# A change to a kernel

A Trainium2 kernel in Tile. Each change is traced through the code before it is run; then its result is given, and at the end why.

## The inputs

From the reference program:

~~~python
D_MODEL = 1024
BATCH = 1
SEQ = 256
DEPTH = 2
N_META = 16
MIX_WIDTH = D_MODEL
HEAD_DIM = 64
SB_WIDTH = MIX_WIDTH // 4
SB_HEADS = SB_WIDTH // HEAD_DIM
SB_BLOCK = 128
DN_WIDTH = MIX_WIDTH // 4
DN_HEADS = DN_WIDTH // HEAD_DIM
DN_CONV = 4
DN_CHUNK = 64
S5_WIDTH = MIX_WIDTH - SB_WIDTH - DN_WIDTH
S5_GROUP = 16
S5_GROUPS = S5_WIDTH // S5_GROUP
S5_STATE = 64
D_FF = ((8 * D_MODEL // 3 + 127) // 128) * 128
IN_SPLITS = (SB_WIDTH, SB_WIDTH, SB_WIDTH, 3 * DN_WIDTH, DN_WIDTH, DN_HEADS, DN_HEADS, S5_WIDTH)
IN_WIDTH = sum(IN_SPLITS)
EPS = 1e-6
kernel_name = 'hymba_sb_deltanet_s5_macaron'
_first_inputs = setup_inputs
_narrow_inputs = setup_inputs
~~~

The reference program's inputs, by name, type and shape:

~~~text
x: float32 [1, 256, 1024]
meta_tokens: float32 [16, 1024]
ffn1_norm: float32 [2, 1024]
ffn1_w_gate: float32 [2, 1024, 2816]
ffn1_w_up: float32 [2, 1024, 2816]
ffn1_w_down: float32 [2, 2816, 1024]
mix_norm: float32 [2, 1024]
w_in: float32 [2, 1024, 2312]
sb_out_norm: float32 [2, 64]
dn_conv_w: float32 [2, 4, 768]
dn_a_log: float32 [2, 4]
dn_dt_bias: float32 [2, 4]
dn_out_norm: float32 [2, 64]
s5_a_re: float32 [2, 32, 64]
s5_a_im: float32 [2, 32, 64]
s5_log_dt: float32 [2, 32]
s5_b_re: float32 [2, 32, 64, 16]
s5_b_im: float32 [2, 32, 64, 16]
s5_c_re: float32 [2, 32, 16, 64]
s5_c_im: float32 [2, 32, 16, 64]
s5_d: float32 [2, 512]
s5_w_glu: float32 [2, 512, 512]
s5_b_glu: float32 [2, 512]
s5_out_norm: float32 [2, 512]
w_out: float32 [2, 1024, 1024]
ffn2_norm: float32 [2, 1024]
ffn2_w_gate: float32 [2, 1024, 2816]
ffn2_w_up: float32 [2, 1024, 2816]
ffn2_w_down: float32 [2, 2816, 1024]
final_norm: float32 [1024]
~~~

## The kernel

This version passes the check below. Parts that the changes do not touch are left out, as marked.

~~~python
import math
from contextlib import ExitStack
from itertools import chain
import concourse.bass as bass
import concourse.tile as tile
from concourse import mybir
from concourse._compat import with_exitstack
F32 = mybir.dt.float32
F32R = mybir.dt.float32r
BF16 = mybir.dt.bfloat16
I32 = mybir.dt.int32
AF = mybir.ActivationFunctionType
# ... lines 13 to 15 left out
P = 128
NMETA = 16
SEQ = 256
T = NMETA + SEQ
TP = 288
D = 1024
NB = D // P
# ... lines 23 to 25 left out
DEPTH = 2
NQ = 16
NCH = T // 4
EPS = 1e-6
MAGIC = 12582912.0
# ... lines 31 to 45 stand in the diff
SET_LNEXP = "natural_log_exp_and_others"
SET_GELU = "gelu_apprx_tanh_and_others"
def bc(ap, axis, n):
    return ap.unsqueeze(axis).to_broadcast([*ap.shape[:axis], n, *ap.shape[axis:]])
def f32(ap):
    return ap.bitcast(F32)
class Trunk:
    def __init__(self, ctx, tc, a, out):
# ... lines 54 to 62 left out
        self.first = []
        self.since = []
# ... lines 65 to 71 stand in the diff
        self.tc.add_manual_dep(
            after, before.name,
            mybir.DependencyInfo(mybir.DependencyClass.NoSync, mybir.DependencyReason.DATA),
            reason="activation tables",
        )
    def phase(self, name):
        if name == self.set:
            return
        self.set = name
        i = self.nc.scalar.preload_act_table_set(name)
        i = getattr(i, "ins", i)
        for p in self.since:
            self.order(i, p)
        if not self.since and self.load_ins is not None:
            self.order(i, self.load_ins)
        self.since = []
        self.load_ins = i
    def act(self, out, in_, func, **k):
        i = self.nc.scalar.activation(out, in_, func, **k)
        i = getattr(i, "ins", i)
        if self.load_ins is not None:
            self.order(i, self.load_ins)
        self.since.append(i)
    def rsqrt(self, out, x, **k):
        self.act(out, x, AF.Ln, **k)
        self.act(out, out, AF.Exp, scale=-0.5)
    def newton(self, r, x, t, n=1, bias=0.0):
        V = self.nc.vector
        V.scalar_tensor_tensor(t, x, n * bias, r, op0=ALU.add, op1=ALU.mult)
        V.scalar_tensor_tensor(t, t, -0.5 / n, r, op0=ALU.mult, op1=ALU.mult)
        i = V.scalar_tensor_tensor(r, t, 1.5, r, op0=ALU.add, op1=ALU.mult)
        self.last_root = getattr(i, "ins", i)
    def weights(self, src, kn, cols, tiles=None):
# ... lines 105 to 108 left out
        for s, c0, c1 in src if isinstance(src, list) else [(src, 0, cols)]:
            nc.sync.dma_start(view(r)[:, :, c0:c1], s.rearrange("(k p) f -> p k f", p=P))
# ... lines 111 to 113 left out
        e = nc.gpsimd if self.nw in self.on_pool else nc.vector
        e.tensor_tensor(l[:, :n], r[:, :n], f32(h[:, :n]), op=ALU.subtract)
# ... lines 116 to 125 stand in the diff
        blocks = blocks or self.blocks
        nb = (cols + P - 1) // P
        ps = [self.psum(tags[i % len(tags)], "proj") for i in range(nb)]
        for k0 in blocks:
            rows = slice(k0 * P, k0 * P + 512)
            s = [(w[rows], c0, c1) for w, c0, c1 in src] if isinstance(src, list) else src[rows]
            h, l = self.first.pop() if self.first else self.weights(s, 4, cols)
# ... lines 133 to 148 left out
    def start(self):
        nc, c = self.nc, self.const
        V, G = nc.vector, nc.gpsimd
        with self.tc.tile_pool(name="mk", bufs=1) as t:
# ... lines 153 to 155 left out
            self.ident = c.tile([P, P], F32, name="ident")
            V.tensor_tensor(self.ident, J, I, op=ALU.is_equal)
            self.eps = c.tile([P, 1], F32, name="eps")
# ... lines 159 to 167 left out
    def masks(self, t):
        nc, c = self.nc, self.const
        V, G, PE = nc.vector, nc.gpsimd, nc.tensor
        mk = lambda nm, sh=[P, P], d=F32: c.tile(sh, d, name=nm)
        tmp = lambda nm, d=F32: t.tile([P, 4, P], d, tag=nm, name=f"mk{nm}")
# ... lines 173 to 175 left out
        G.iota(J, [[0, P]], base=0, channel_multiplier=1)
        G.iota(I, [[1, P]], base=0, channel_multiplier=0)
# ... lines 178 to 180 left out
        V.tensor_tensor(self.triI, J, I, op=ALU.is_le)
        V.tensor_tensor(self.sl, J, I, op=ALU.is_gt)
        V.tensor_tensor(self.nsufI, J, I, op=ALU.is_ge)
        V.tensor_scalar(self.nsufI, self.nsufI, -1.0, None, op0=ALU.mult)
        su = ft[:, 0]
        V.tensor_tensor(su, J, I, op=ALU.is_lt)
# ... lines 187 to 191 left out
        self.bd8, self.bd64 = EQ[3], EQ[6]
# ... lines 193 to 207 left out
        V.tensor_tensor(self.triBD, self.triI, EQ[5], op=ALU.mult)
        V.tensor_tensor(self.slBD, self.sl, EQ[5], op=ALU.mult)
        yield
        self.negl = mk("negl", [P, P], BF16)
        V.tensor_scalar(self.negl, self.sl, NEG, None, op0=ALU.mult)
# ... lines 213 to 224 left out
        G.iota(ii, [[1, NCH]], base=0, channel_multiplier=0)
# ... lines 226 to 264 left out
        self.dng = g("dn_out_norm", pat="p (l b) -> p l b", l=DEPTH)
# ... lines 266 to 268 left out
    def finish_params(self, t, sel):
        nc, a, c = self.nc, self.a, self.const
        V, PE = nc.vector, nc.tensor
# ... lines 272 to 282 left out
        pv = p[:, :16].rearrange("p (i l h) -> p i l h", i=2, l=DEPTH)
# ... lines 284 to 289 left out
    def load_x(self):
        nc = self.nc
        self.xT = self.res.tile([P, NB, T], F32, name="xT")
        self.xh = self.res.tile([P, NB, T], F32R, name="xh")
        self.xl = self.res.tile([P, NB, T], F32R, name="xl")
        with self.tc.tile_pool(name="xin", bufs=1, reuse_waits="tile") as xp:
# ... lines 296 to 306 left out
            for b in range(NB):
                p = self.psum("abcd"[b // 2], "ptx")
                for i in range(3):
                    t, t0, n = ts[b // 4, i]
# ... lines 311 to 313 left out
    def norm_begin(self, name, l):
        self.gt = self.gain[name][:, l]
        self.acc = None
    def split(self, x, b, t0=0):
        g, h = self.gt[:, b:b + 1], self.xh[:, b, t0:]
        self.nc.scalar.activation(h, x, AF.Copy, scale=g)
        self.nc.vector.scalar_tensor_tensor(self.xl[:, b, t0:], x, g, f32(h), op0=ALU.mult, op1=ALU.subtract)
    def square(self, b, late, t0=0, pool=None):
        nc = self.nc
        sq = (pool or self.small).tile([P, T], F32, tag="sq", name="sq", bufs=4 if pool else 2)
        nc.scalar.activation(sq[:, t0:], self.xT[:, b, t0:], AF.Square)
        if self.acc is None:
            self.acc = sq
        else:
            acc = self.small.tile([P, T], F32, tag="acc", name="acc", bufs=2)
            e = nc.vector if late else nc.gpsimd
# ... lines 330 to 336 stand in the diff
        PE = self.nc.tensor
        p = self.psum(tag, "pms")
        PE.matmul(p[:, t0:T], self.ones, acc[:, t0:T], start=True, stop=True)
        self.rsqrt(out[:, t0:], p[:, t0:T], scale=1.0 / n, bias=self.eps)
        t = self.small.tile([P, T], F32, tag="nt", name="nt", bufs=1)
        self.newton(out[:, t0:], p[:, t0:T], t[:, t0:], n, EPS)
    def norm_end(self, t0=0):
# ... lines 344 to 350 stand in the diff
            self.phase(SET_SILU)
    def ffn(self, which, l, nxt):
        nc, a = self.nc, self.a
        V, G, PE = nc.vector, nc.gpsimd, nc.tensor
        last = nxt is None
        wg, wu, wd = (a[f"{which}_w_{n}"][l] for n in ("gate", "up", "down"))
        t0 = NMETA if last else 0
        N = T - t0
        self.norm_end(t0)
        R = self.R[:, t0:]
        with ExitStack() as es:
# ... lines 362 to 369 left out
            for c in range(F // 256):
                cs = slice(c * 256, c * 256 + 256)
# ... lines 372 to 412 left out
    def tokens_out(self, tmp):
# ... lines 414 to 418 left out
        for half in range(2):
            for i in range(2):
                p = self.psum("c", "pxt")
                for bb in range(4):
                    b = half * 4 + bb
                    t0 = NMETA + i * P
# ... lines 425 to 427 left out
    def down_last(self, wd, hh, hl, tmp):
        nc = self.nc
        V, G, A, PE = nc.vector, nc.gpsimd, nc.scalar, nc.tensor
# ... lines 431 to 477 left out
        V = self.nc.vector
# ... lines 479 to 482 left out
        V.tensor_scalar(k, k, MAGIC, None, op0=ALU.subtract)
# ... lines 484 to 490 left out
        V.tensor_scalar(k, k, 127.0, 8388608.0, op0=ALU.add, op1=ALU.mult)
        V.tensor_copy(ki, k)
        V.tensor_tensor(o, pl, ki.bitcast(F32), op=ALU.mult)
    def s5_alloc(self):
        c, G = self.const, self.nc.gpsimd
        self.W1 = [c.tile([P, NQ, P], F32, name=f"W1{i}") for i in range(2)]
        self.W2 = [c.tile([P, NQ, 4, 2, 16], F32, name=f"W2{i}") for i in range(2)]
# ... lines 498 to 500 left out
        self.cs = c.tile([P, NQ, NCH], F32, name="cs")
        self.sn = c.tile([P, NQ, NCH], F32, name="sn")
        self.dec = c.tile([P, NQ, NCH], F32, name="dec")
        self.quarter = c.tile([P, 1], F32, name="quarter")
        G.memset(self.quarter, 1.5707964)
    def s5_tables(self, l, tmp):
        nc, a = self.nc, self.a
        V, G, PE = nc.vector, nc.gpsimd, nc.tensor
# ... lines 509 to 535 left out
        t, t2, q4 = small("t"), small("t2"), small("q4")
        r = frac(small("r"), f, t)
        rc = small("rc")
        V.tensor_scalar(q4, r, 0.25, None, op0=ALU.add)
# ... lines 540 to 546 left out
        V.tensor_scalar(ex, ex, 1.0, None, op0=ALU.subtract)
        xc, po = small("xc"), small("po")
# ... lines 549 to 559 left out
        V.tensor_scalar(e1, em, 1.0, None, op0=ALU.add)
# ... lines 561 to 598 left out
        V.tensor_scalar(q4, r, 4.0, None, op0=ALU.mult)
        frac(r4, q4, t)
        V.tensor_scalar(byrow(r4h), pairs(r4), 6144.0, 6144.0, op0=ALU.add, op1=ALU.subtract)
# ... lines 602 to 628 left out
        t3 = scratch("t3", [P, NQ, 16])
# ... lines 630 to 638 left out
        for o, src in enumerate((a["s5_c_re"][l], a["s5_c_im"][l])):
# ... lines 640 to 645 left out
            pv = p.rearrange("p (q g c) -> p q g c", g=2, c=16)
# ... lines 647 to 676 left out
        for b in range(2):
# ... lines 678 to 697 left out
            for h in range(2):
# ... lines 699 to 708 left out
                pv = p[:32, :256].rearrange("p (q k c) -> p (q k) c", k=4, c=16)
                for g in range(2):
                    V.tensor_scalar(rv[:, :, g], pv, (self.triI[:32, 15:16], self.sl[:32, 15:16])[g], None, op0=ALU.mult)
                V.tensor_tensor(R0[:, :, 0:32], R0[:, :, 0:32], Dd, op=ALU.add)
                for j in range(4):
                    r = 32 * (3 - j)
                    nc.scalar.copy(self.M0[r:r + 32, hs, 32 * j:], R0[:, :, :P - 32 * j])
# ... lines 716 to 757 stand in the diff
        for b in range(4):
            q = 4 * b + r
# ... lines 760 to 770 stand in the diff
        return self.tmp.tile([P, TP], F32, tag="dc", name=nm, bufs=6)
    def cv(self, nm):
        return self.tmp.tile([P, TP], F32, tag="cv", name=nm, bufs=3)
    def m1024(self, nm):
        return self.tmp.tile([P, 1024], F32, tag="m", name=nm, bufs=1)
# ... lines 776 to 778 left out
    def dn_products(self, rhs, t, tt, tag):
        V, PE = self.nc.vector, self.nc.tensor
        kn = self.kn
# ... lines 782 to 794 left out
    def dn_gates(self, l, qkv, ba):
        nc, tmp = self.nc, self.tmp
        V, G, A, PE = nc.vector, nc.gpsimd, nc.scalar, nc.tensor
        psum = lambda nm: self.psum("d", nm)
        tl = self.dn_tile
# ... lines 800 to 804 left out
        for c in range(2):
            PE.transpose(pg[:, 8 * c:8 * c + 8], ba[:8, P * c:P * c + P], self.ident[:8, :8])
        sel = self.ident[:8, :8].rearrange("k (x h) -> k h x", x=2)
        for h in range(4):
            PE.matmul(pg[32 * h:32 * h + 32, 16:18], ba[:8, 256:288], sel[:, h, :], start=True, stop=True)
        pgv = pg[:, :16].rearrange("p (c x h) -> p c x h", c=2, x=2)
        b8 = lambda t: t[:, 0:8].rearrange("p (c h) -> p c h", c=2)
        V.tensor_copy(b8(bet), pgv[:, :, 0, :])
        V.tensor_copy(bet[:, 8:9], pg[:, 16:17])
# ... lines 814 to 825 stand in the diff
        for par in range(2):
            s = slice(4 * par, 4 * par + 4)
            V.tensor_tensor(gs[:, s].rearrange("p (c b) i -> p c b i", c=2), bc(bc(self.sl, 1, 2), 1, 2), bc(gv[:, par], 3, P), op=ALU.mult)
            pd = psum("pdc")
            PE.matmul(pd, self.identb, bc(self.negl, 1, 4), start=True, stop=False)
# ... lines 831 to 836 stand in the diff
        PE.matmul(pc[:, 9:17], self.sl, g[:, 0:8], start=True, stop=True)
        PE.matmul(pc[:, 17:25], self.ones, g[:, 0:8], start=True, stop=True)
        ex = tl([P, 25], "ex")
        self.act(ex, pc[:, 0:25], AF.Exp)
        self.eg, self.egl, self.el = ex[:, 0:9], ex[:, 9:17], ex[:, 17:25]
        self.beg = tl([P, 9], "beg")
        V.scalar_tensor_tensor(self.beg, bet[:, :9], -1.0, self.eg, op0=ALU.mult, op1=ALU.mult)
        gst, Et = tl([P, P], "gst"), tl([P, 32], "Et")
        V.tensor_scalar(gst, self.slBD, g[:, 8:9], None, op0=ALU.mult)
        pd = psum("pdt")
        PE.matmul(pd[:, 0:32], gst, self.triIc, start=True, stop=True)
# ... lines 848 to 868 stand in the diff
        psum = lambda nm: self.psum("d", nm)
        tl, c288, LT, TTf = self.dn_tile, self.c288, self.LT, self.TTf
        quad = [slice(32 * q, 32 * q + 32) for q in range(4)]
        t9 = lambda nm: c288(nm).rearrange("p (u i) -> p u i", i=32)
        fl = lambda t: t.rearrange("p u i -> p (u i)")
        L32 = tl([P, 9, 32], "L32")
        for q, s in enumerate(quad):
# ... lines 876 to 878 left out
        V.tensor_tensor(L8, L32, bc(self.m8c, 1, 9), op=ALU.mult)
# ... lines 880 to 886 left out
        p2 = psum("pl8t")
# ... lines 888 to 893 left out
        for k in range(2):
            G.tensor_tensor(Lm[k], L32, bc(self.lev[k], 1, 9), op=ALU.mult)
        TT8, t8 = tl([P, 9, 8], "TT8"), tl([P, 9, 8], "t8")
        G.tensor_copy(TT8, bc(self.id8, 1, 9))
        for j in range(7):
            G.tensor_tensor(t8[:, :, j + 1:], Lb[:, :, j + 1:, j], TT8[:, :, j:j + 1].to_broadcast([P, 9, 7 - j]), op=ALU.mult)
            G.tensor_tensor(TT8[:, :, j + 1:], TT8[:, :, j + 1:], t8[:, :, j + 1:], op=ALU.subtract)
        TT32, T32 = t9("TT32"), t9("T32")
# ... lines 902 to 907 stand in the diff
                for s in quad:
# ... lines 909 to 914 stand in the diff
                    PE.matmul(py[s, u * 32:u * 32 + 32], TT32[s, u, :], X[s, u, :], start=True, stop=True)
            Tn, TT32 = t9("T32"), t9("TT32")
# ... lines 917 to 922 stand in the diff
        for u in range(8):
            for s, e in pr:
                PE.matmul(px[e, u * 32:u * 32 + 32], LT[s, u, e], T32[s, u, :], start=True, stop=True)
        t8x32 = lambda i: self.kb[:, i:i + 256].rearrange("p (u i) -> p u i", i=32)
        X = t8x32(0)
        for i, (s, e) in enumerate(pr):
            (V.tensor_copy if i else A.copy)(fl(X[e]), px[e, :256])
        T64 = t8x32(256)[:64]
        G.tensor_copy(T64[0:32], T32[0:32, 0:8])
# ... lines 932 to 937 stand in the diff
        for u in range(8):
            for s, e in pr:
                PE.matmul(py[s, u * 32:u * 32 + 32], X[e, u, :], TT32[e, u, :], start=True, stop=True)
        V.tensor_scalar(fl(T64[32:64]), py[32:64, 256:512], -1.0, None, op0=ALU.mult)
        for i, (s, e) in enumerate(pr):
            if i:
# ... lines 944 to 949 stand in the diff
        for u in range(8):
            PE.matmul(px[hi, u * 32:u * 32 + 32], LT[lo, u, hi], T64[:, u, :], start=True, stop=True)
        A.copy(X[hi, :, 0:32], px[hi, :256].rearrange("p (u i) -> p u i", i=32))
        px = psum("px4")
# ... lines 954 to 965 stand in the diff
        psum = lambda nm: self.psum("d", nm)
        tl, hsl, kn, TTf = self.dn_tile, self.hsl, self.kn, self.TTf
# ... lines 968 to 970 left out
        pn = self.psum("b", "pn")
        for b in range(2):
            sq = self.cv("sq")
            A.activation(sq, qkv[:, b, :], AF.Square)
            for c in range(2):
                PE.matmul(pn[:, 4 * c + 2 * b:4 * c + 2 * b + 2], sq[:, c * P:c * P + P], self.bd64[:, 0::64], start=True, stop=True)
            for x in range(2):
                PE.matmul(pn[quad[2 * b + x], 8:9], sq[:, 256:288], self.bd64[:, 64 * x:64 * x + 1], start=True, stop=True)
# ... lines 979 to 986 stand in the diff
            for b in range(2):
                PE.transpose(pv[:, b * P:b * P + P], qkv[:, 4 + b, c * P:c * P + P], self.ident)
                PE.transpose(pv[:, 256 + b * P:256 + b * P + P], kn[:, b, c * P:c * P + P], self.ident)
            v, k = tl([P, 4, 64], "vb", 2), tl([P, 4, 64], "kg", 2)
            pvv = pv.rearrange("p (h d) -> p h d", d=64)
            V.tensor_tensor(v, pvv[:, 0:4], bc(bet[:, 4 * c:4 * c + 4], 2, 64), op=ALU.mult)
            V.tensor_tensor(k, pvv[:, 4:8], bc(egl[:, 4 * c:4 * c + 4], 2, 64), op=ALU.mult)
            vb.append(v)
            kg.append(k)
        pv = self.psum("b", "pvt")
        for h in range(4):
# ... lines 998 to 1003 stand in the diff
        v4 = lambda t: t.rearrange("p (h d) -> p h d", d=64)
        S = None
        for c in range(2):
            ts = slice(c * P, c * P + P)
            r = vb[c]
            if c:
                t = r = v4(ds[:, 0:256])
                for par in range(2):
                    pk = psum("pk")
                    hs = hsl(par)
                    for b in range(2):
                        PE.matmul(pk[:, b * 64:b * 64 + 64], kn[hs, b, ts], S[hs, b, :], start=True, stop=True)
                        PE.matmul(pk[:, 128 + b * 64:128 + b * 64 + 64], qn[hs, b, ts], S[hs, b, :], start=True, stop=True)
                    pkv = pk[:, :256].rearrange("p (x h d) -> p x h d", x=2, d=64)
                    s = slice(4 * c + par, 4 * c + 4, 2)
# ... lines 1019 to 1029 stand in the diff
            for h in range(4):
                PE.matmul(pS[:, 256 + h * 64:256 + h * 64 + 64], AT[:, unit(c, h), :], v[:, h, :], start=True, stop=True)
            Sn = qf[:, 1408 + 128 * c:1536 + 128 * c].rearrange("p (b d) -> p b d", d=64)
            if c == 0:
                A.copy(Sn.rearrange("p b d -> p (b d)"), pS[:, :128])
                A.copy(o[:, 0:4].rearrange("p h d -> p (h d)"), pS[:, 256:])
            else:
                for h in range(4):
                    V.scalar_tensor_tensor(Sn[hsl(h), h // 2, :], S[hsl(h), h // 2, :], el[hsl(h), 4 + h:5 + h],
# ... lines 1039 to 1044 stand in the diff
            PE.matmul(pk[q, 0:64], kn[hsl(h), h // 2, 256:288], S[hsl(h), h // 2, :], start=True, stop=True)
            PE.matmul(pk[q, 64:128], qn[hsl(h), h // 2, 256:288], S[hsl(h), h // 2, :], start=True, stop=True)
# ... lines 1047 to 1059 stand in the diff
        A.activation(sq, o, AF.Square)
        R = self.dn_tile([P, 9], "oR")
        V.tensor_reduce(R, sq, axis=AX.X, op=ALU.add)
        V.scalar_tensor_tensor(R, R, 1.0 / 64, self.eq, op0=ALU.mult, op1=ALU.add)
        r, t = self.dn_tile([P, 9], "or"), self.dn_tile([P, 9], "ot")
        self.rsqrt(r, R)
        self.newton(r, R, t)
        V.tensor_tensor(o, o, bc(r, 2, 64), op=ALU.mult)
    def dn_out(self, zg, g, slot):
        nc = self.nc
        V, G, A, PE = nc.vector, nc.gpsimd, nc.scalar, nc.tensor
        o, hsl = self.o, self.hsl
        od = self.dn_tile([P, 2, 64], "od")
        G.tensor_copy(od, bc(o[:, 8], 1, 2))
        for b in range(2):
            po = self.psum("d", "po")
            for c in range(2):
                PE.transpose(po[:, c * P:c * P + P], o[:, 4 * c + 2 * b:4 * c + 2 * b + 2].rearrange("p h d -> p (h d)"), self.ident)
            PE.transpose(po[:, 256:256 + P], od.rearrange("p x d -> p (x d)"), self.ident)
            y = self.c288("dy")[:, :T]
            V.tensor_tensor(y[:, :256], po[:, :256], zg[:, b, :256], op=ALU.mult)
            for h in (2 * b, 2 * b + 1):
                V.tensor_tensor(y[hsl(h), 256:T], po[hsl(h), 256 + 32 * h:256 + 32 * h + 16], zg[hsl(h), b, 256:T], op=ALU.mult)
            A.activation(self.xh[:, slot + b, :], y, AF.Copy, scale=g)
            V.scalar_tensor_tensor(self.xl[:, slot + b, :], y, g, f32(self.xh[:, slot + b, :]), op0=ALU.mult, op1=ALU.subtract)
    def sb(self, l, q, k, v, slot):
        nc, tmp = self.nc, self.tmp
        V, G, A, PE = nc.vector, nc.gpsimd, nc.scalar, nc.tensor
        psum = lambda nm: self.psum("c", nm)
# ... lines 1089 to 1105 stand in the diff
                PE.matmul(pz[:, c0:c0 + n], self.identb, self.negs[:, :n], start=False, stop=True, **skip)
            PE.matmul(pz[:16, 416:432], k[hs, b, 256:272], q[hs, b, 256:272], start=False, stop=True, **skip)
            e = ef[:, (h % 4) * 432:(h % 4) * 432 + 432]
            self.act(e, pz[:, :432], AF.Abs)
            self.act(e, e, AF.Exp, scale=-1.0)
            self.act(e, e, AF.Ln, bias=1.0)
            V.scalar_tensor_tensor(e, pz[:, :432], 0.0, e, op0=ALU.max, op1=ALU.add)
            Z[h] = pz, e
        def weights(h):
            pz, e = Z[h]
            PE.matmul(pz[:, 0:432], self.nsufI, e, start=False, stop=False, **skip)
            PE.matmul(pz[:, 128:272], self.nones, e[:, 272:416], start=False, stop=False, **skip)
# ... lines 1118 to 1124 stand in the diff
                PE.matmul(p[:, 128:272], vt[1][:, h, :], W[h][:, 272:416], start=False, stop=False)
# ... lines 1126 to 1132 stand in the diff
            V.scalar_tensor_tensor(y, po[:, :T], self.sbg[:, l], r, op0=ALU.mult, op1=ALU.mult)
# ... lines 1134 to 1141 stand in the diff
        gh, gl = self.xh[:, 4:8], self.xl[:, 4:8]
        th, rs = (self.s5_tile(nm).rearrange("p o b c -> p o (b c)") for nm in ("th", "rs"))
        tokens = lambda t: t.rearrange("p (t c) -> p c t", t=4)
        inner = lambda t: t.rearrange("p (c t) -> p c t", t=4)
        for b in range(4):
            A.activation(gh[:, b, :], gy[:, b, :], AF.Copy)
            V.tensor_tensor(gl[:, b, :], gy[:, b, :], f32(gh[:, b, :]), op=ALU.subtract)
        for c in range(2):
            ps = [self.psum("a", "pglu") for _ in range(2)]
            h, lo = self.weights(self.a["s5_w_glu"][l][:, c * 256:c * 256 + 256], 4, 256)
            for j in range(2):
                for kk in range(4):
                    self.mm3(ps[j][:, :T], h[:, kk, j * P:j * P + P], lo[:, kk, j * P:j * P + P],
                             gh[:, kk, :], gl[:, kk, :], kk == 0, kk == 3)
            for j in range(2):
                b = 2 * c + j
# ... lines 1158 to 1163 stand in the diff
            V.scalar_tensor_tensor(inner(gl[:, b, :]), tokens(gy[:, b, :]), g, inner(f32(gh[:, b, :])), op0=ALU.mult, op1=ALU.subtract)
        acc = rs[:, 0]
        for b in range(4):
            s = self.cv("gsq")[:, :T] if b else acc
# ... lines 1168 to 1175 stand in the diff
        for j, p in enumerate(ps):
            w = min(P, cols - j * P)
            for k in range(NB):
                self.mm3(p[:w, :T], h[:, k, j * P:j * P + w], l[:, k, j * P:j * P + w],
                         self.xh[:, k, :], self.xl[:, k, :], k == 0, k == NB - 1)
        return ps
    def mixer(self, l, nxt):
        nc, a = self.nc, self.a
# ... lines 1184 to 1191 stand in the diff
        with ExitStack() as es:
            self.tmp = tmp = es.enter_context(self.tc.tile_pool(name="mix", bufs=1, reuse_waits="tile"))
            qkv = tmp.tile([P, 6, TP], F32, name="qkv")
            G.memset(qkv[:, :, T:], 0.0)
            ba = tmp.tile([8, TP], F32, name="ba")
            G.memset(ba[:, T:], 0.0)
            def conv(b):
                src = w_in[:, 768 + b * P:768 + b * P + P]
                if b == 2:
                    p, pb = self.unit([(src, 0, P), (w_in[:, 1792:1800], P, P + 8)], P + 8, "ab")
                    V.tensor_tensor(ba[:, :T], pb[:8, :T], R[:8], op=ALU.mult)
                else:
                    p, = self.unit(src, P)
                pad, y = self.cv("pad"), qkv[:, b, :T]
                G.memset(pad[:, 0:3], 0.0)
                V.tensor_tensor(pad[:, 3:3 + T], p[:, :T], R, op=ALU.mult)
# ... lines 1208 to 1271 stand in the diff
                n = sum(len(g) for g in ks)
                ps = [self.psum(tag[i % len(tag)], "proj") for i in range(2)]
                h, w = self.weights(w_out[lo * P:(lo + n) * P, d0 * P:d0 * P + 256], n, 256)
                for g in ks:
                    for j in range(2):
                        js = slice(j * P, j * P + P)
                        for k in g:
                            self.mm3(ps[j][:, :T - t0], h[:, k - lo, js], w[:, k - lo, js],
                                     self.xh[:, k, t0:], self.xl[:, k, t0:], k == ks[0][0], k == ks[-1][-1])
                for j in range(2):
                    x_, p = self.xT[:, d0 + j, t0:], ps[j][:, :T - t0]
                    if x == "S":
                        y = self.cv("sy")[:, :T - t0]
# ... lines 1285 to 1302 stand in the diff
        self.phase(SET_LNEXP)
        self.start()
# ... lines 1305 to 1317 left out
def kernel(**inputs):
# ... lines 1319 to 1324 left out
    arrays, args = {}, {}
    for name in _INS:
        a = _np.ascontiguousarray(inputs[name])
        arrays[f"in_{name}_dram"] = a
        args[name] = nc.dram_tensor(f"in_{name}_dram", a.shape, _mybir.dt.from_np(a.dtype), kind="ExternalInput").ap()
# ... lines 1330 to 1335 left out
~~~

## The check

Each version is built for the chip and then run in the instruction-level simulator with its race detector on. The run must end, and the outputs must be finite and agree with the reference within bounds. A version can fail by a data race, a semaphore race, a deadlock, NaN or inf, wrong values, a read of memory that it has not written, or a refusal by the build. The simulator fills memory that was never written with NaN and refuses most reads of bytes that still belong to an earlier tile. Tile gives a tile its slot at its first write; tiles of one tag take their slots in the order in which the code first writes them, while other ready work may be reordered; a deadlock over slots is found when the kernel is built.

## Change 1, to the kernel above

~~~diff
--- before.py
+++ after.py
@@ -31,15 +31,10 @@
 TWO_PI = 6.283185
 NEG = -1e30
 TOK = ((0, 128), (128, 128), (256, 16))
-FIRST, SECOND, URGENT, THIRD = 4000, 1500, 0, 0
-SBP = 0
-ORD = "csrqgbmn"
-WOUT = "SnY"
-OTAG, NTAG, ZT = "d", "c", "cccd"
-HORD = (0, 1, 4, 2, 5, 3, 8, 6, 7, 9)
 SA, SB = 1, 1
-CONV, UORD, ZK = (0, 1, 4, 5), (0, 1, 2, 3), 0
-ON_POOL = (5, 7, 20, 25)
+MIX = "C2 C3 U0 g U1 g g U2 g g g U3 g Q0 p0 p1 Q1 t0 p2 p3 K0 i t1 K1 a a t2 C0 a a i C1 i t3 a a i C4 i a a i C5 l i " \
+      "y0 V0 i y1 V1 i y2 Z0 y3 Z1 v r r r r x r r x r n a r r r a S4 S6 m o S0 S2"
+ON_POOL = (5, 7, 10, 15, 20, 25)
 NBUF = (3, 2, 3)
 LO_POOL = 5
 SET_SILU = "silu_and_others"
@@ -65,7 +60,6 @@
         self.nw = 0
         self.on_pool = ()
         self.blocks = (0, 4)
-        self.behind = None
     def psum(self, tag, nm):
         return self.ps.tile([P, 512], F32, tag=tag, name=nm, bufs=2)
     def order(self, after, before):
@@ -116,10 +110,7 @@
         return view(h), view(l)
     def mm3(self, p, wh, wl, xh, xl, first, last):
         mm = self.nc.tensor.matmul
-        i = mm(p, wh, xh, start=first, stop=False)
-        if self.behind is not None:
-            self.order(getattr(i, "ins", i), self.behind)
-            self.behind = None
+        mm(p, wh, xh, start=first, stop=False)
         mm(p, wh, xl, start=False, stop=False)
         mm(p, wl, xh, start=False, stop=last)
     def project_g(self, src, cols, tags, t0=0, blocks=None):
@@ -330,7 +321,7 @@
             e.tensor_tensor(acc[:, t0:], self.acc[:, t0:], sq[:, t0:], op=ALU.add)
             self.acc = acc
     def norm_block(self, b, late, t0=0):
-        with self.tc.high_priority(URGENT):
+        with self.tc.high_priority(0):
             self.split(self.xT[:, b, t0:], b, t0)
             self.square(b, late, t0)
     def rms(self, acc, n, t0, out, tag="c"):
@@ -344,7 +335,7 @@
         if self.acc is None:
             return
         self.R = self.small.tile([P, T], F32, tag="R", name="R", bufs=1)
-        with self.tc.high_priority(URGENT):
+        with self.tc.high_priority(0):
             self.phase(SET_LNEXP)
             self.rms(self.acc, D, t0, self.R)
             self.acc = None
@@ -716,42 +707,39 @@
                 yield
     def s5_tile(self, nm):
         return self.tmp.tile([P, 2, 4, NCH], F32, tag="s5w", name=nm, bufs=2)
-    def s5(self, u):
-        nc, tmp = self.nc, self.tmp
-        V, G, A, PE = nc.vector, nc.gpsimd, nc.scalar, nc.tensor
-        tl = self.s5_tile
-        self.U = U = tmp.tile([P, 4, 4, NCH], F32, name="s5U")
-        for r in range(4):
-            for j in range(4):
-                o = U[32 * (3 - j):32 * (3 - j) + 32, r]
-                i = u[32 * r:32 * r + 32, :, j * NCH:j * NCH + NCH]
-                (V.tensor_copy if j % 2 else A.copy)(o, i)
-        self.S = []
-        for r in range(4):
-            z = tmp.tile([P, 2, 4, NCH], F32, name=f"s5z{r}")
-            cs, sn, dec = (t[:, 4 * r:4 * r + 4] for t in (self.cs, self.sn, self.dec))
-            p = []
-            for o in range(2):
-                p.append(self.psum("b", "pinc"))
-                for b in range(4):
-                    PE.matmul(p[o][:, b * NCH:(b + 1) * NCH], self.W1[o][:, 4 * b + r, :], U[:, r, b, :], start=True, stop=True)
-            pv = [t[:, :T].rearrange("p (b c) -> p b c", b=4) for t in p]
-            w, x = tl("w"), tl("x")
-            V.tensor_tensor(w[:, 0], pv[0], cs, op=ALU.mult)
-            V.scalar_tensor_tensor(x[:, 1], pv[0], -1.0, sn, op0=ALU.mult, op1=ALU.mult)
-            V.tensor_tensor(w[:, 1], pv[1], cs, op=ALU.mult)
-            V.tensor_tensor(x[:, 0], pv[1], sn, op=ALU.mult)
-            flat = lambda t: t.rearrange("p b c -> p (b c)")
-            V.tensor_tensor(z, w, x, op=ALU.add)
-            for o in range(2):
-                V.tensor_tensor_scan(flat(z[:, o]), flat(dec), flat(z[:, o]), 0.0, op0=ALU.mult, op1=ALU.add)
-            w, x = tl("w"), tl("x")
-            V.tensor_tensor(w, z, bc(cs, 1, 2), op=ALU.mult)
-            V.tensor_tensor(x, z, bc(sn, 1, 2), op=ALU.mult)
-            G.memset(z[:, :, :, 0:1], 0.0)
-            V.tensor_tensor(z[:, 0, :, 1:], w[:, 0, :, :-1], x[:, 1, :, :-1], op=ALU.subtract)
-            V.tensor_tensor(z[:, 1, :, 1:], w[:, 1, :, :-1], x[:, 0, :, :-1], op=ALU.add)
-            self.S.append(z)
+    def s5_inputs(self, u, r):
+        tmp, A, PE = self.tmp, self.nc.scalar, self.nc.tensor
+        if r == 0:
+            self.U = tmp.tile([P, 4, 4, NCH], F32, name="s5U")
+            self.S = [tmp.tile([P, 2, 4, NCH], F32, name=f"s5z{i}") for i in range(4)]
+            for k in range(4):
+                for j in range(4):
+                    o = self.U[32 * (3 - j):32 * (3 - j) + 32, k]
+                    i = u[32 * k:32 * k + 32, :, j * NCH:j * NCH + NCH]
+                    (self.nc.vector.tensor_copy if j % 2 else A.copy)(o, i)
+        for o in range(2):
+            p = self.psum("b", "pinc")
+            for b in range(4):
+                PE.matmul(p[:, b * NCH:(b + 1) * NCH], self.W1[o][:, 4 * b + r, :], self.U[:, r, b, :], start=True, stop=True)
+            A.copy(self.S[r][:, o], p[:, :T].rearrange("p (b c) -> p b c", b=4))
+    def s5_states(self, r):
+        V, G = self.nc.vector, self.nc.gpsimd
+        z, tl = self.S[r], self.s5_tile
+        cs, sn, dec = (t[:, 4 * r:4 * r + 4] for t in (self.cs, self.sn, self.dec))
+        flat = lambda t: t.rearrange("p b c -> p (b c)")
+        w, x = tl("w"), tl("x")
+        V.tensor_tensor(w, z, bc(cs, 1, 2), op=ALU.mult)
+        V.tensor_tensor(x[:, 0], z[:, 1], sn, op=ALU.mult)
+        V.scalar_tensor_tensor(flat(x[:, 1]), flat(z[:, 0]), -1.0, flat(sn), op0=ALU.mult, op1=ALU.mult)
+        V.tensor_tensor(z, w, x, op=ALU.add)
+        for o in range(2):
+            V.tensor_tensor_scan(flat(z[:, o]), flat(dec), flat(z[:, o]), 0.0, op0=ALU.mult, op1=ALU.add)
+        w, x = tl("w"), tl("x")
+        V.tensor_tensor(w, z, bc(cs, 1, 2), op=ALU.mult)
+        V.tensor_tensor(x, z, bc(sn, 1, 2), op=ALU.mult)
+        G.memset(z[:, :, :, 0:1], 0.0)
+        V.tensor_tensor(z[:, 0, :, 1:], w[:, 0, :, :-1], x[:, 1, :, :-1], op=ALU.subtract)
+        V.tensor_tensor(z[:, 1, :, 1:], w[:, 1, :, :-1], x[:, 0, :, :-1], op=ALU.add)
     def s5_outputs(self, u, r):
         PE = self.nc.tensor
         p = self.psum("b", "pY")
@@ -760,11 +748,10 @@
             po = p[:, b * NCH:(b + 1) * NCH]
             PE.matmul(po, self.M0[:, q, :], self.U[:, r, b, :], start=True, stop=False)
             for k in range(2):
-                i = PE.matmul(po, self.W2[k][:, q].rearrange("p k g c -> p (k g c)"), self.S[r][:, k, b], start=False, stop=k == 1)
+                PE.matmul(po, self.W2[k][:, q].rearrange("p k g c -> p (k g c)"), self.S[r][:, k, b], start=False, stop=k == 1)
         for t in range(4):
             o = u[32 * r:32 * r + 32, :, t * NCH:t * NCH + NCH]
             self.act(o, p[32 * t:32 * t + 32, :T].rearrange("p (b c) -> p b c", b=4), AF.Gelu_apprx_tanh)
-        return getattr(i, "ins", i)
     def dn_tile(self, sh, nm, b=1):
         return self.tmp.tile(sh, F32, tag="d_" + nm, name=nm, bufs=b)
     def c288(self, nm):
@@ -814,12 +801,23 @@
         V.tensor_tensor(b8(x), pgv[:, :, 1, :], b8(dtb), op=ALU.add)
         V.tensor_tensor(x[:, 8:9], pg[:, 17:18], dtb[:, 8:9], op=ALU.add)
         self.bet = bet
+        yield
         self.phase(SET_LNEXP)
         V.scalar_tensor_tensor(g, x, -1.0, x, op0=ALU.mult, op1=ALU.min)
         self.act(g, g, AF.Exp)
         self.act(g, g, AF.Ln, bias=1.0)
         V.scalar_tensor_tensor(g, x, 0.0, g, op0=ALU.max, op1=ALU.add)
         V.tensor_tensor(g, g, nea, op=ALU.mult)
+        self.kn, kb = tl([P, 2, TP], "kn"), tl([P, 2, TP], "kb")
+        for b in range(2):
+            k, sq = qkv[:, 2 + b, :], self.c288("sq")
+            A.activation(sq, k, AF.Square)
+            p = self.psum("c", "pn")
+            PE.matmul(p[:, :TP], self.bd64, sq, start=True, stop=True)
+            self.rsqrt(sq, p[:, :TP], bias=self.eps)
+            self.newton(sq, p[:, :TP], self.c288("knt"), 1, EPS)
+            V.tensor_tensor(self.kn[:, b, :], k, sq, op=ALU.mult)
+        yield
         self.E = tl([P, 8, P], "E")
         gs = self.m1024("gs").rearrange("p (u i) -> p u i", u=8)
         gv = g[:, 0:8].rearrange("p (c b x) -> p x c b", c=2, b=2)
@@ -831,6 +829,7 @@
             for u in range(4):
                 PE.matmul(pd[:, u * P:u * P + P], gs[:, 4 * par + u, :], self.triI, start=False, stop=u == 3)
             self.act(self.E[:, s].rearrange("p u i -> p (u i)"), pd, AF.Exp)
+            yield
         pc = psum("pc")
         PE.matmul(pc[:, 0:8], self.triI, g[:, 0:8], start=True, stop=True)
         PE.matmul(pc[:, 8:9], self.triBD, g[:, 8:9], start=True, stop=True)
@@ -848,21 +847,16 @@
         self.act(Et, pd[:, 0:32], AF.Exp)
         V.tensor_tensor(Et, Et, self.triIc, op=ALU.mult)
         self.Et = Et
-        self.kn, kb = tl([P, 2, TP], "kn"), tl([P, 2, TP], "kb")
+        yield
         for b in range(2):
-            k, sq = qkv[:, 2 + b, :], self.c288("sq")
-            A.activation(sq, k, AF.Square)
-            p = self.psum("c", "pn")
-            PE.matmul(p[:, :TP], self.bd64, sq, start=True, stop=True)
-            self.rsqrt(sq, p[:, :TP], bias=self.eps)
-            self.newton(sq, p[:, :TP], self.c288("knt"), 1, EPS)
             p = self.psum("c", "pbeta")
             PE.matmul(p[:, :TP], self.sel4[:, b, :], ba[:4], start=True, stop=True)
-            V.tensor_tensor(self.kn[:, b, :], k, sq, op=ALU.mult)
             V.tensor_tensor(kb[:, b, :], self.kn[:, b, :], p[:, :TP], op=ALU.mult)
+        yield
         self.LT, self.LTt = tl([P, 8, P], "LT"), tl([P, 32], "LTt")
         self.dn_products(kb, self.LT, self.LTt, "d")
         self.kb = kb.rearrange("p b t -> p (b t)")
+        yield
     def dn_inverse(self):
         nc = self.nc
         V, G, A, PE = nc.vector, nc.gpsimd, nc.scalar, nc.tensor
@@ -902,6 +896,7 @@
         G.tensor_tensor(TT32.rearrange("p u (b i) -> p u b i", b=4), bc(TT8, 2, 4),
                         bc(self.m8c.rearrange("p (b i) -> p b i", b=4), 1, 9), op=ALU.mult)
         V.transpose(fl(T32), fl(TT32))
+        yield
         for k in range(2):
             px = psum("px")
             for u in range(9):
@@ -909,6 +904,7 @@
                     PE.matmul(px[s, u * 32:u * 32 + 32], Lm[k][s, u, :], T32[s, u, :], start=True, stop=True)
             X = t9("X32")
             A.copy(fl(X), px[:, :TP])
+            yield
             py = psum("py")
             for u in range(9):
                 for s in quad:
@@ -917,6 +913,7 @@
             V.tensor_tensor(fl(Tn), fl(T32), py[:, :TP], op=ALU.subtract)
             V.transpose(fl(TT32), fl(Tn))
             T32 = Tn
+            yield
         self.TTt = tl([P, 32], "TTt")
         px = psum("px2")
         pr = [(slice(64 * p, 64 * p + 32), slice(64 * p + 32, 64 * p + 64)) for p in range(2)]
@@ -932,6 +929,7 @@
         for q, s in enumerate(quad):
             (A.copy if q % 2 else G.tensor_copy)(TTf[s, :, s], TT32[s, 0:8])
         G.tensor_copy(self.TTt, TT32[:, 8])
+        yield
         py = psum("py2")
         for u in range(8):
             PE.matmul(py[32:64, 256 + u * 32:256 + u * 32 + 32], TT32[32:64, u, :], X[32:64, u, :], start=True, stop=True)
@@ -944,6 +942,7 @@
                 V.tensor_scalar(TTf[s, :, e], py[s, :256].rearrange("p (u i) -> p u i", i=32), -1.0, None, op0=ALU.mult)
             else:
                 A.activation(TTf[s, :, e], py[s, :256].rearrange("p (u i) -> p u i", i=32), AF.Copy, scale=-1.0)
+        yield
         lo, hi = slice(0, 64), slice(64, 128)
         X = self.m1024("X128")[:, :512].rearrange("p (u i) -> p u i", i=64)
         px = psum("px3")
@@ -954,12 +953,14 @@
         for u in range(8):
             PE.matmul(px[hi, u * 32:u * 32 + 32], LT[32:64, u, hi], T32[32:64, u, :], start=True, stop=True)
         V.tensor_copy(X[hi, :, 32:64], px[hi, :256].rearrange("p (u i) -> p u i", i=32))
+        yield
         py = psum("py3")
         for u in range(8):
             PE.matmul(py[lo, u * 64:u * 64 + 64], X[hi, u, :], TTf[hi, u, hi], start=True, stop=True)
         pv = py.rearrange("p (u i) -> p u i", i=64)
         V.tensor_scalar(TTf[lo, 0:4, hi], pv[lo, 0:4], -1.0, None, op0=ALU.mult)
         A.activation(TTf[lo, 4:8, hi], pv[lo, 4:8], AF.Copy, scale=-1.0)
+        yield
     def dn_rest(self, qkv):
         nc = self.nc
         V, G, A, PE = nc.vector, nc.gpsimd, nc.scalar, nc.tensor
@@ -979,8 +980,10 @@
         self.eq = eq = tl([P, 9], "eq")
         V.tensor_scalar(eq, pn[:, 0:9], EPS, 64 * EPS, op0=ALU.add, op1=ALU.mult)
         qn = qkv[:, 0:2]
+        yield
         AT, ATt = self.E, self.Et
         self.dn_products(qn, AT, ATt, "b")
+        yield
         vb, kg = [], []
         for c in range(2):
             pv = self.psum("b", "pv")
@@ -998,6 +1001,7 @@
             PE.matmul(pv[32 * h:32 * h + 32, 0:64], qkv[hsl(h), 4 + h // 2, 256:288], self.ident[hsl(h), hsl(h)], start=True, stop=True)
         vbt = tl([P, 64], "vbt")
         V.tensor_scalar(vbt, pv[:, 0:64], bet[:, 8:9], None, op0=ALU.mult)
+        yield
         qf = qkv.rearrange("p b t -> p (b t)")
         self.o = o = qf[:, 576:1152].rearrange("p (u d) -> p u d", d=64)
         ds = tl([P, 512], "ds")
@@ -1019,11 +1023,13 @@
                     V.tensor_tensor(t[:, par::2], pkv[:, 0], bc(beg[:, s], 2, 64), op=ALU.mult)
                     V.tensor_tensor(o[:, s], pkv[:, 1], bc(eg[:, s], 2, 64), op=ALU.mult)
                 V.tensor_tensor(r, vb[c], t, op=ALU.add)
+                yield
             pv = psum("pvn")
             for h in range(4):
                 PE.matmul(pv[:, h * 64:h * 64 + 64], TTf[:, unit(c, h), :], r[:, h, :], start=True, stop=True)
             v = v4(qf[:, 1152:1408] if c else ds[:, 256:512])
             A.copy(v.rearrange("p h d -> p (h d)"), pv[:, :256])
+            yield
             pS = psum("pS")
             for h in range(4):
                 PE.matmul(pS[hsl(h), (h // 2) * 64:(h // 2) * 64 + 64], kg[c][:, h, :], v[:, h, :], start=True, stop=True)
@@ -1039,6 +1045,7 @@
                                            pS[hsl(h), (h // 2) * 64:(h // 2) * 64 + 64], op0=ALU.mult, op1=ALU.add)
                 V.tensor_tensor(o[:, 4:8], o[:, 4:8], pS[:, 256:].rearrange("p (h d) -> p h d", d=64), op=ALU.add)
             S = Sn
+            yield
         pk = psum("pkt")
         for h in range(4):
             q = quad[h]
@@ -1047,13 +1054,16 @@
         r, v = tl([P, 64], "rt2"), tl([P, 64], "vnt")
         V.scalar_tensor_tensor(r, pk[:, 0:64], beg[:, 8:9], vbt, op0=ALU.mult, op1=ALU.add)
         V.tensor_scalar(o[:, 8], pk[:, 64:128], eg[:, 8:9], None, op0=ALU.mult)
+        yield
         pv = psum("pvt2")
         for q in quad:
             PE.matmul(pv[q, 0:64], self.TTt[q, :], r[q, :], start=True, stop=True)
         A.copy(v, pv[:, 0:64])
+        yield
         for q in quad:
             PE.matmul(pv[q, 64:128], ATt[q, :], v[q, :], start=True, stop=True)
         V.tensor_tensor(o[:, 8], o[:, 8], pv[:, 64:128], op=ALU.add)
+        yield
     def dn_norm(self):
         V, A, o = self.nc.vector, self.nc.scalar, self.o
         sq = self.m1024("osq")[:, :576].rearrange("p (u d) -> p u d", d=64)
@@ -1089,17 +1099,19 @@
         flat = lambda t: t.rearrange("p q m -> p (q m)")
         wf, ef = flat(self.W1[0]), flat(self.W1[1])
         vt = [t.rearrange("p (h d) -> p h d", d=64) for t in (wf[:, 1728:1984], ef[:, 1728:1984], tmp.tile([P, 256], F32, name="vt"))]
-        for c, (t0, n) in enumerate(TOK):
-            pv = psum("pvs")
-            for b in range(2):
-                PE.transpose(pv[:n, b * P:b * P + P], v[:, b, t0:t0 + n], self.ident)
-            A.copy(vt[c][:n], pv[:n, :256].rearrange("p (h d) -> p h d", d=64))
+        def values():
+            for c, (t0, n) in enumerate(TOK):
+                pv = psum("pvs")
+                for b in range(2):
+                    PE.transpose(pv[:n, b * P:b * P + P], v[:, b, t0:t0 + n], self.ident)
+                A.copy(vt[c][:n], pv[:n, :256].rearrange("p (h d) -> p h d", d=64))
+        self.sb_values = values
         W = [wf[:, h * 432:h * 432 + 432] for h in range(4)]
         Z = {}
         skip = dict(skip_group_check=True)
         def scores(h):
             hs, b = slice(64 * (h % 2), 64 * (h % 2) + 64), h // 2
-            pz = self.psum(ZT[h], "pz")
+            pz = psum("pz")
             PE.matmul(pz[:, 0:272], k[hs, b, 0:128], q[hs, b, 0:272], start=True, stop=False, **skip)
             PE.matmul(pz[:, 272:416], k[hs, b, 128:256], q[hs, b, 128:272], start=False, stop=True, **skip)
             for c0, n in ((0, P), (272, P), (416, 16)):
@@ -1118,7 +1130,7 @@
             PE.matmul(pz[:, 256:432].rearrange("p (x i) -> p x i", i=16)[:, 0::9], self.nones, bc(e[:, 416:432], 1, 2), start=False, stop=True, **skip)
             self.act(W[h], pz[:, :432], AF.Exp)
         def outputs(b):
-            po = self.psum(OTAG, "pob")
+            po = self.psum("d", "pob")
             for h in (2 * b, 2 * b + 1):
                 p = po[64 * (h % 2):64 * (h % 2) + 64]
                 PE.matmul(p[:, 0:272], vt[0][:, h, :], W[h][:, 0:272], start=True, stop=False)
@@ -1126,7 +1138,7 @@
                 PE.matmul(p[:, 256:272], vt[2][:16, h, :], W[h][:16, 416:432], start=False, stop=True)
             r, y = self.cv("sbr")[:, :T], self.cv("sby")[:, :T]
             A.activation(r, po[:, :T], AF.Square)
-            pn = self.psum(NTAG, "pnb")
+            pn = psum("pnb")
             PE.matmul(pn[:, :T], self.bd64, r, start=True, stop=True)
             self.rsqrt(r, pn[:, :T], scale=1.0 / 64, bias=self.eps)
             self.newton(r, pn[:, :T], y, 64, EPS)
@@ -1134,8 +1146,10 @@
             h = self.xh[:, slot + b, :]
             A.activation(h, y, AF.Copy)
             V.tensor_tensor(self.xl[:, slot + b, :], y, f32(h), op=ALU.subtract)
-        for x in HORD:
-            (scores if x < 4 else weights if x < 8 else outputs)(x % 4)
+        for f, x in ((scores, 0), (scores, 1), (weights, 0), (scores, 2), (weights, 1), (scores, 3),
+                     (weights, 2), (weights, 3), (outputs, 0), (outputs, 1)):
+            f(x)
+            yield
     def glu(self, l, gy):
         nc = self.nc
         V, G, A = nc.vector, nc.gpsimd, nc.scalar
@@ -1158,6 +1172,8 @@
                 t = th[:, j]
                 self.act(t, ps[j][:, :T], AF.Tanh, scale=0.5, bias=self.bglu[:, l, b:b + 1])
                 V.scalar_tensor_tensor(gy[:, b, :], t, 1.0, gy[:, b, :], op0=ALU.add, op1=ALU.mult)
+            if c == 0:
+                yield
         for b in range(4):
             g = self.s5g[:, l, b:b + 1]
             A.activation(inner(gh[:, b, :]), tokens(gy[:, b, :]), AF.Copy, scale=g)
@@ -1168,8 +1184,8 @@
             A.activation(inner(s), tokens(gy[:, b, :]), AF.Square)
             if b:
                 V.tensor_tensor(acc, acc, s, op=ALU.add)
-        self.R5 = rs[:, 1]
-        return acc
+        self.R5, self.acc = rs[:, 1], acc
+        yield
     def unit(self, src, cols, tags="a"):
         ps = [self.psum(t, "proj") for t in tags]
         h, l = self.weights(src, NB, cols)
@@ -1184,8 +1200,6 @@
         V, G, A, PE = nc.vector, nc.gpsimd, nc.scalar, nc.tensor
         w_in, w_out = a["w_in"][l], a["w_out"][l]
         t0 = NMETA if l == DEPTH - 1 else 0
-        first = lambda: self.tc.high_priority(FIRST)
-        second = lambda: self.tc.high_priority(SECOND)
         self.norm_end()
         R = self.R
         self.on_pool, self.nw = ON_POOL, -1
@@ -1208,64 +1222,31 @@
                 A.activation(y, pad[:, 0:T], AF.Copy, scale=self.cw[:, l, 0, b:b + 1])
                 for k in range(1, 4):
                     V.scalar_tensor_tensor(y, pad[:, k:k + T], self.cw[:, l, k, b:b + 1], y, op0=ALU.mult, op1=ALU.add)
-                self.act(y, y, AF.Silu)
-            conv(2)
-            conv(3)
-            with first():
-                self.dn_gates(l, qkv, ba)
-                self.dn_inverse()
+                if b in (2, 3):
+                    self.act(y, y, AF.Silu)
             u = tmp.tile([P, 4, T], F32, name="s5u")
-            for b in range(4):
+            zr = tmp.tile([P, 2, T], F32, name="pz")
+            q, k, v = (tmp.tile([P, 2, T], F32, name=f"p{n}") for n in "qkv")
+            def s5_in(b):
                 p, = self.unit(w_in[:, 1800 + b * P:1800 + b * P + P], P, "ba"[b % 2])
                 i = lambda t: t.rearrange("p (c j) -> p c j", j=4)
                 V.tensor_tensor(u[:, b, :].rearrange("p (j c) -> p c j", j=4), i(p[:, :T]), i(R), op=ALU.mult)
-            zr = tmp.tile([P, 2, T], F32, name="pz")
             def proj(c0, dst, b):
                 p, = self.unit(w_in[:, c0 + b * P:c0 + b * P + P], P)
                 V.scalar_tensor_tensor(dst[:, b, :], p[:, :T], 0.125 if c0 == 0 else 1.0, R, op0=ALU.mult, op1=ALU.mult)
-            q, k, v = (tmp.tile([P, 2, T], F32, name=f"p{n}") for n in "qkv")
             def do_z(b):
                 proj(1536, zr, b)
                 t = self.cv("zt")[:, :T]
                 self.act(t, zr[:, b, :], AF.Tanh, scale=0.5)
                 V.scalar_tensor_tensor(zr[:, b, :], t, 1.0, zr[:, b, :], op0=ALU.add, op1=ALU.mult)
-            def do_s5():
-                with self.tc.high_priority(THIRD):
-                    self.s5(u)
-            def do_rest():
-                with first():
-                    self.dn_rest(qkv)
-            def do_qkv():
-                for c0, dst in ((0, q), (256, k)):
-                    for b in range(2):
-                        proj(c0, dst, b)
-            def do_sb():
-                with self.tc.high_priority(SBP):
-                    self.phase(SET_LNEXP)
-                    self.sb(l, q, k, v, 0)
-            def do_conv():
+            def silu():
                 self.phase(SET_SILU)
-                for b in CONV:
-                    conv(b)
-            def do_glu():
-                with second():
-                    self.phase(SET_GELU)
-                    units = (proj, 512, v, 0), (proj, 512, v, 1), (do_z, 0), (do_z, 1)
-                    for r, (f, *args) in enumerate(units):
-                        self.behind = self.s5_outputs(u, r)
-                        f(*args)
-                    self.acc = self.glu(l, u)
-                    self.phase(SET_LNEXP)
-            def do_norm():
-                with first():
-                    self.dn_norm()
-            def do_r5():
-                with second():
-                    self.rms(self.acc, 4 * 512, 0, self.R5, "b")
-            steps = dict(s=do_s5, r=do_rest, q=do_qkv, b=do_sb, c=do_conv, g=do_glu, n=do_norm, m=do_r5)
-            for x in ORD:
-                steps[x]()
-            rows = dict(S=((4, 5, 6, 7),), B=((0, 1),), D=((2, 3),), X=((0, 1), (2, 3)), Y=((2, 3), (0, 1)))
+                for b in (0, 4):
+                    self.act(qkv[:, b:b + 2, :T], qkv[:, b:b + 2, :T], AF.Silu)
+                self.phase(SET_GELU)
+            def norms():
+                self.phase(SET_LNEXP)
+            rows = dict(S=((4, 5, 6, 7),), Y=((0, 1), (2, 3)))
             def w_out_part(x, d0, tag):
                 ks = rows[x]
                 lo = min(k for g in ks for k in g)
@@ -1285,18 +1266,27 @@
                         V.tensor_tensor(y, p, self.R5[:, t0:], op=ALU.mult)
                         p = y
                     V.tensor_tensor(x_, p, x_, op=ALU.add)
-            for x in WOUT:
-                if x == "n":
-                    with first():
-                        self.dn_out(zr, self.dng[:, l], 2)
-                    continue
-                if x == WOUT[-1]:
-                    self.norm_begin(*nxt)
-                for d0 in (4, 6, 0, 2):
-                    w_out_part(x, d0, "ab"[d0 // 2 % 2])
-                    if x == WOUT[-1]:
-                        for d in {4: (4, 5), 6: (6, 7), 0: (), 2: (0, 1, 2, 3)}[d0]:
-                            self.norm_block(d, d0 == 2, t0)
+            chains = dict(g=self.dn_gates(l, qkv, ba), i=self.dn_inverse(), r=self.dn_rest(qkv),
+                          a=self.sb(l, q, k, v, 0), x=self.glu(l, u))
+            steps = dict(C=conv, U=s5_in, Q=lambda b: proj(0, q, b), K=lambda b: proj(256, k, b), V=lambda b: proj(512, v, b),
+                         Z=do_z, p=lambda r: self.s5_inputs(u, r), t=self.s5_states, y=lambda r: self.s5_outputs(u, r),
+                         l=silu, v=lambda: self.sb_values(), n=norms, S=lambda d0: w_out_part("S", d0, "ab"[d0 // 2 % 2]),
+                         o=lambda: (self.dn_norm(), self.dn_out(zr, self.dng[:, l], 2)),
+                         m=lambda: self.rms(self.acc, 4 * 512, 0, self.R5, "b"))
+            done = len(nc.cur_bb.bb.instructions)
+            for x in MIX.split():
+                if x in chains:
+                    next(chains[x], None)
+                else:
+                    steps[x[0]](*(int(n) for n in x[1:]))
+            pe = [i for i in nc.cur_bb.bb.instructions[done:] if i.engine == mybir.EngineType.PE]
+            for i, j in zip(pe, pe[1:]):
+                self.order(j, i)
+            self.norm_begin(*nxt)
+            for d0 in (4, 6, 0, 2):
+                w_out_part("Y", d0, "ab"[d0 // 2 % 2])
+                for d in {4: (4, 5), 6: (6, 7), 0: (), 2: (0, 1, 2, 3)}[d0]:
+                    self.norm_block(d, d0 == 2, t0)
             self.blocks = (4, 0)
         self.on_pool = ()
     def run(self):
~~~

### Trace

1. Hunks, in the diff's order.
   - Constants: the order strings go, `MIX` arrives, and `ON_POOL` gains 10 and 15 and loses nothing else.
   - `behind` is removed from `__init__` and `mm3`. `URGENT` becomes 0, its old value.
   - `s5` splits into `s5_inputs` and `s5_states`: PSUM tag b, tag s5w, tiles `s5U` and `s5z0..3`. `s5_outputs` loses its return.
   - `dn_gates`, `dn_inverse`, `dn_rest`, `sb` and `glu` become generators. `kn` moves earlier in `dn_gates`.
   - `sb`: all `pz` take PSUM tag c, `pob` keeps d, `pnb` keeps c, and values are deferred to `sb_values`.
   - `mixer`: a loop over `MIX` drives chains and steps, then PE instructions are linked pairwise. Silu of blocks 0, 1, 4, 5 moves to `silu`.

2. How does the loop drive the chains? `next(chains[x], None)` runs one piece, from one yield to the next. Nothing drains a generator afterwards, so each letter must occur as often as its chain has pieces. The counts must be done by hand.

3. Chain g. Yields in `dn_gates`: after `self.bet = bet` (1), after the `kn` loop (2), one for each `par` (3, 4), after `self.Et = Et` (5), after `kb` (6), at the end (7). `MIX` has `g`, `g g`, `g g g`, `g`: seven. All the code runs.

4. Chain i. Yields: after `V.transpose(fl(T32), fl(TT32))` (1), two for each k (2 to 5), after the `TTt` copy (6), after the `py2` results (7), after X128 (8), at the end (9). `MIX` has i after K0, before and after C1, before and after C4, before C5, after l, after V0, after V1: nine. Complete.

5. Chain a has ten (f, x) pairs. `MIX` has four pairs `a a`, which makes eight, then one after `n` and one after the `r r r`: ten. Chain x has two yields, at `c == 0` and at the end, and two x. Both are complete.

6. Chain r, `dn_rest`:
   - Piece 1 ends after `qn = qkv[:, 0:2]`, piece 2 after `dn_products`, piece 3 after `vbt`.
   - Loop trip c = 0 skips `if c:`; it yields after `A.copy(v...)` (4) and after `S = Sn` (5).
   - Trip c = 1 yields after `V.tensor_tensor(r, vb[c], t, op=ALU.add)` (6), after the copy (7), after `S = Sn` (8).
   - Tail: piece 9 ends after `V.tensor_scalar(o[:, 8], pk[:, 64:128], eg[:, 8:9], ...)`, piece 10 after `A.copy(v, pv[:, 0:64])`.
   - Piece 11 holds `PE.matmul(pv[q, 64:128], ATt[q, :], v[q, :], ...)` and `V.tensor_tensor(o[:, 8], o[:, 8], pv[:, 64:128], op=ALU.add)`.

   `MIX` gives `r r r r x r r x r n a r r r a`: 4 + 2 + 1 + 3 = 10. The first string line holds no r. Piece 11 is never run.

7. What does that omission do? `o[:, 8]` was written in piece 9 as the read of the earlier state, `q S` scaled by `eg`. The term inside the last chunk, `ATt` times `v`, is never added. Step `o` then calls `dn_norm` and `dn_out`. `G.tensor_copy(od, bc(o[:, 8], 1, 2))` feeds `po[:, 256:256 + P]`, which fills `y[hsl(h), 256:T]`, the 16 positions 256 to 271. These are real tokens, since T = 272 and output starts at 16. The missing term includes each token's own contribution, so it is not a rounding matter. All four delta heads in both layers are affected, and the values stay finite because `o[:, 8]` was written and normalised.

8. Could something fail before the comparison? The PE links: each `self.order(j, i)` goes forward in code order, so the links alone make no cycle. A deadlock would need a tile whose release comes later in code than the write reusing its slot. On tag c, `pz0` and `pz1` hold both slots. Piece `weights(0)` ends with `self.act(W[h], pz[:, :432], AF.Exp)`, before `scores(2)` writes. `weights(1)` precedes `scores(3)`. The steps between, t2, C0, i, C1, t3, C4, use no tag c: conv uses a, the inverse uses d. The `pn` and `pbeta` tiles of c are finished in the g pieces, before the first a.

9. Tag d: `pvt2` is open across the yield after piece 10, and `outputs(1)` then takes `pob` on d. There are two slots; and with piece 11 not emitted the last reader of `pvt2` is the `A.copy`. It closes. Tag b: each `pinc` is emptied by an `A.copy` in the same trip; `pY` is emptied by the four Gelu reads in its step.

10. Does `sb` overwrite `W1` too early? `ef` and `wf` are views of `W1[1]` and `W1[0]`, read by `s5_inputs`. p0 to p3 all stand before K0, and the first a follows K1, so those reads come first in code. `vt` is filled by `v`, after V0 and V1, and read first by `outputs(0)` after n.

11. `s5_states`: `z` is filled for both o by `s5_inputs` before each t. `w = z*cs`, `x[:,0] = z1*sn`, `x[:,1] = -z0*sn` give the same sums as before. `x` is wholly written before `z = w + x`. `U` is filled at r = 0, after U0 to U3, and y writes `u` later. Four s5w tiles per t rotate through two slots; the first pair's last read is `V.tensor_tensor(z, w, x, op=ALU.add)`, before the second pair is written.

12. Tables: Silu of blocks 2 and 3 precedes `self.phase(SET_LNEXP)` in g piece 2. The eight score and weight pieces run before `l`; the Tanh of `do_z` and `glu` and the Gelu run between `l` and `n`; both `outputs`, `m` and `o` follow `n`. Silu on 0, 1, 4, 5 is done in `l`, before the first r. `glu` overwrites `xh[:, 4:8]` only after Z1, the last projection reading it.

13. New operands: `A.copy` moves PSUM to SBUF in fp32, which the PSUM page of the Trainium skill allows ScalarE to read. The added Pool numbers only pick the engine for an SBUF subtract. How `nc.cur_bb.bb.instructions` is kept is not printed, so nothing is claimed from it.

14. Weighing: one fault is certain on every schedule, the eleventh piece of `dn_rest` left suspended. Nothing printed raises a build refusal, a cycle or an unwritten read before it. The forecast is finite output that disagrees with the reference at the last 16 tokens.

Verdict before the run: it gives wrong values (chance of passing: 4 in 100).

### Result

The version read memory that it had not written, or went out of bounds.

~~~text
RuntimeError: Attempt to read data for sbuf tensor rs_4467 (id: 558) accessed memory that's potentially conflicting with
  - x_3912 (line 709, id: 520)
~~~

## Trying a fix

The message says that a read of `rs_4467` met bytes still owned by `x_3912`; line 709 belongs to `x_3912` and is the allocation in `s5_tile`, tag s5w, two slots. `glu` takes `th` and `rs` there, so `rs` inherits the slot of the last `x`. Its second piece writes only `rs[:, 0]`; `self.R5 = rs[:, 1]` is written by `rms` in step `m`. `MIX` runs `S4 S6 m`, and `w_out_part("S", ...)` multiplies by `self.R5`, so two calls read it unwritten. Formerly `m` ended `ORD`, before `WOUT`. A repair must put `m` after the second `x`, and for the activation tables after `n`, yet before `S4`; separate storage would still be unwritten. The same string also lacks the eleventh `r` of steps 6 and 14, which is added before `o`.

~~~diff
--- before.py
+++ after.py
@@ -34,5 +34,5 @@
 SA, SB = 1, 1
 MIX = "C2 C3 U0 g U1 g g U2 g g g U3 g Q0 p0 p1 Q1 t0 p2 p3 K0 i t1 K1 a a t2 C0 a a i C1 i t3 a a i C4 i a a i C5 l i " \
-      "y0 V0 i y1 V1 i y2 Z0 y3 Z1 v r r r r x r r x r n a r r r a S4 S6 m o S0 S2"
+      "y0 V0 i y1 V1 i y2 Z0 y3 Z1 v r r r r x r r x r n a r r r a r m S4 S6 o S0 S2"
 ON_POOL = (5, 7, 10, 15, 20, 25)
 NBUF = (3, 2, 3)
~~~

`rms` now writes all 272 columns of `R5` before any S part reads them, and the eleventh `r` adds the missing tail term before `o`. The tables are already set by `n`. `pvt2` stays open over `outputs(1)`, but tag d has two slots and `pob` needs one; `pms` on tag b closes before S6. No space is added. The remaining risk is a fault in left-out lines that the early stop hid. A pass is likely. Chance of passing: 86 in 100.

The patched version passed the check.

The pass confirms the two edits together: `m` now precedes `S4`, and the added `r` completes `dn_rest`. That is a cure, not a silenced check. No run tested the `r` alone, and the patched version was not run on a chip. Since PE instructions are linked in code order, the matmuls of S4 and S6 can no longer precede the one of `m`. The loop over `MIX` still never checks that each chain has ended. The text before the patch says that `m` formerly ended `ORD`; in fact `n`, the `dn_norm` step, followed it, and all of `ORD` still ran before `WOUT`.

## Why change 1 failed

The check states the rule that decides the case: most reads of bytes that still belong to an earlier tile are refused, this one included. A first write to one half of a tile claims its slot, but does not fill the other half. The earlier kernel was protected because all of `ORD`, `m` included, ran before any letter of `WOUT`.

The missing piece has its own rule: a suspended generator emits nothing after its last yield unless it is resumed. Before the change `dn_rest` was a plain call and ran whole.

A chip would be harmed. In code order the read comes first, so the S5 terms added to output blocks 4 to 7 are scaled by stale `x` data instead of the norm factor; S0 and S2 come after `m`. This follows from the code; not run on a chip.

The trace in hindsight. The miss lies between steps 11 and 12. Step 11 followed the `s5w` tag through `s5_states` and stopped there, although `glu` takes `th` and `rs` from the same tag. Step 12 placed "`m` and `o`" after `n` for the activation tables, without asking who reads the result of `m`. No step visited `S4 S6`, which stand before `m` in the string that was being counted; setting `self.R5, self.acc = rs[:, 1], acc` beside the read in `w_out_part` would have shown the unwritten half. Step 14's claim that nothing printed raises an unwritten read before the comparison is therefore false.

The fault of steps 6 and 7 is real by count, but the wrong values forecast from it were never seen, since the read of `R5` stopped the run first. The patched version does not have it: `n a r r r a r` brings the count to eleven.

To carry over. When explicit step lists replace a fixed order, list for each step the tiles it reads and find the earlier step that writes those very bytes, halves of a shared tile included. Counting each generator's pieces does not show that.
